# A change to a kernel

A Trainium2 kernel in raw Bass. Each change is traced through the code before it is run; then its result is given, and at the end why.

## The inputs

From the reference program:

~~~python
D_MODEL = 1024
BATCH = 1
SEQ = 512
DEPTH = 2
GRID_W = 64
CTX_LEN = 256
HEAD_DIM = 64
A_HEADS = D_MODEL // 128
A_KV_HEADS = A_HEADS // 4
A_GROUP = A_HEADS // A_KV_HEADS
B_HEADS = D_MODEL // 256
B_VDIM = 2 * HEAD_DIM
A_WIDTH = A_HEADS * HEAD_DIM
B_WIDTH = B_HEADS * B_VDIM
D_MIX = A_WIDTH + B_WIDTH
A_Q = A_HEADS * HEAD_DIM
A_KV = A_KV_HEADS * HEAD_DIM
B_QK = B_HEADS * 2 * HEAD_DIM
B_V = B_HEADS * B_VDIM
COL_SIZES = (A_Q, A_KV, A_KV, B_QK, B_QK, B_V)
D_IN = sum(COL_SIZES)
D_FF = ((8 * D_MODEL // 3 + 127) // 128) * 128
CONV_W = 3
Q_BLOCK = 128
ROPE_THETA = 10000.0
EPS = 1e-6
kernel_name = "hybrid_gqa_diffattn_convffn_dit"
_drawn_inputs = setup_inputs
def setup_inputs(seed: int = 0) -> dict:
    key = jax.random.key(seed)
    ks = jax.random.split(key, 24)
    f32 = jnp.float32
    nrm = lambda k, shape, s: jax.random.normal(k, shape, f32) * s
    return {
        "x": nrm(ks[0], (BATCH, SEQ, D_MODEL), 1.0),
        "c": nrm(ks[1], (BATCH, D_MODEL), 1.0),
        "ctx": nrm(ks[2], (BATCH, CTX_LEN, D_MODEL), 1.0),
        "c_ctx": nrm(ks[3], (D_MODEL,), 1.0),
        "w_ada": nrm(ks[4], (DEPTH, D_MODEL, 6 * D_MODEL), 0.3 * D_MODEL ** -0.5),
        "b_ada": nrm(ks[5], (DEPTH, 6 * D_MODEL), 0.02),
        "g_attn": 1.0 + nrm(ks[6], (DEPTH, D_MODEL), 0.02),
        "w_in": nrm(ks[7], (DEPTH, D_MODEL, D_IN), D_MODEL ** -0.5),
        "g_qa": 1.0 + nrm(ks[8], (DEPTH, HEAD_DIM), 0.02),
        "g_ka": 1.0 + nrm(ks[9], (DEPTH, HEAD_DIM), 0.02),
        "lam_q1": nrm(ks[10], (DEPTH, HEAD_DIM), 0.1),
        "lam_k1": nrm(ks[11], (DEPTH, HEAD_DIM), 0.1),
        "lam_q2": nrm(ks[12], (DEPTH, HEAD_DIM), 0.1),
        "lam_k2": nrm(ks[13], (DEPTH, HEAD_DIM), 0.1),
        "g_sub": 1.0 + nrm(ks[14], (DEPTH, B_VDIM), 0.02),
        "w_o": nrm(ks[15], (DEPTH, D_MIX, D_MODEL), D_MIX ** -0.5),
        "g_ffn": 1.0 + nrm(ks[16], (DEPTH, D_MODEL), 0.02),
        "w_up": nrm(ks[17], (DEPTH, D_MODEL, 2 * D_FF), D_MODEL ** -0.5),
        "conv_w": nrm(ks[18], (DEPTH, CONV_W, 2 * D_FF), CONV_W ** -0.5),
        "conv_b": nrm(ks[19], (DEPTH, 2 * D_FF), 0.02),
        "w_down": nrm(ks[20], (DEPTH, D_FF, D_MODEL), D_FF ** -0.5),
        "g_final": 1.0 + nrm(ks[21], (D_MODEL,), 0.02),
    }
def setup_inputs(seed=0):
    import zlib
    import numpy as np
    out = dict(_drawn_inputs(seed))
    spreads = {}
    factors = {'g_attn': 8.0,
     'g_qa': 8.0,
     'g_ka': 8.0,
     'lam_q1': 8.0,
     'lam_k1': 8.0,
     'lam_q2': 4.483,
     'lam_k2': 3.747,
     'g_sub': 8.0,
     'g_ffn': 8.0,
     'conv_b': 8.0,
     'g_final': 2.742}
    for name, (base, spread) in spreads.items():
        noise = np.random.default_rng([zlib.crc32(name.encode()), seed]).standard_normal(out[name].shape)
        drawn = base * np.exp(spread * noise) if base else spread * noise
        out[name] = __import__('jax').numpy.asarray(drawn.astype(out[name].dtype))
    for name, factor in factors.items():
        out[name] = (out[name] * factor).astype(out[name].dtype)
    return out
~~~

## The kernel

This version passes the check below. Parts that the changes do not touch are left out, as marked.

~~~python
import math
from contextlib import ExitStack
import concourse.bass as bass
from concourse import mybir
D = 1024
DEPTH = 2
SEQ, CTX = 512, 256
TOK = SEQ + CTX
GRID_W = 64
P = 128
HD = 64
KT = D // P
# ... lines 13 to 15 left out
SCALE = HD ** -0.5
N_ADA = 6 * KT
CHUNK = 384
UNIT = 1024
UNIT_K = 2
IN_UNITS = KT // UNIT_K
PARTS = [8, 8, FF_TILES - 16]
# ... lines 23 to 28 stand in the diff
S_BADA = 768
S_GATTN = S_BADA + DEPTH * N_ADA
S_GFFN = S_GATTN + DEPTH * KT
S_GFIN = S_GFFN + DEPTH * KT
S_CONV = S_GFIN + KT
S_GSUB = S_CONV + DEPTH * 2 * FF_TILES * 4
# ... lines 35 to 38 left out
def token_groups(l):
    return [(0, SEQ), (SEQ, TOK)] if l < DEPTH - 1 else [(0, SEQ)]
# ... lines 41 to 53 left out
def chunk_plan():
    plan = []
    for l in range(DEPTH):
        last = l == DEPTH - 1
# ... lines 58 to 102 left out
def attention_plan():
    phases = []
    sid = tid = item_id = 0
    for l in range(DEPTH):
        for p in range(3):
            items = []
            for g, (t0, t1) in enumerate(token_groups(l)):
                keys = range(TOK // P) if g == 0 else range(SEQ // P, TOK // P)
                for h in range(A_HEADS if p == 0 else 2):
                    it = dict(id=item_id, l=l, p=p, g=g, h=h, t0=t0, t1=t1, qt=list(range(t0 // P, t1 // P)),
                              kt=list(keys), maps=1 if p == 0 else 2, first=not items)
                    it["k0"], it["k1"] = keys[0] * P, (keys[-1] + 1) * P
                    it["S"] = []
                    for qi, q in enumerate(it["qt"]):
                        for m in range(it["maps"]):
                            it["S"].append(dict(sid=sid, q=q, qi=qi, m=m, item=it))
                            sid += 1
                    it["T"] = [dict(tid=tid + j, j=j, kt=kt, item=it) for j, kt in enumerate(it["kt"])]
# ... lines 121 to 148 stand in the diff
    f32, f32r, bf16 = mybir.dt.float32, mybir.dt.float32r, mybir.dt.bfloat16
    ALU = mybir.AluOpType
    ACT = mybir.ActivationFunctionType
    AX = mybir.AxisListType
    chunks = chunk_plan()
    phases = attention_plan()
    def chunk_of(l, p, c):
        return chunks[6 * l + 2 * p + c]
    def phase_of(l, p):
        return phases[3 * l + p]
    base = -(-nc.sbuf_base // 64) * 64
    KB = 1024
    R_X = base
    R_H = R_X + 35 * KB
    R_QKV = R_H + 48 * KB
    R_O = R_QKV + 48 * KB
    R_W = R_O + 24 * KB
    R_TAB = R_W + 40 * KB
    R_SMALL = R_TAB + 4 * KB
    at = [R_SMALL]
    def place(name, shape, dt, offset):
        return nc.alloc_sbuf_tensor_at(name, shape, dt, offset=offset)
    def small(name, shape, dt=f32):
        n = 4
        for s in shape[1:]:
            n *= s
        a = place(name, shape, dt, at[0])
# ... lines 176 to 185 stand in the diff
    rope1 = place("rope1", [P, 6, HD], f32, R_X + 28 * KB)
    rope2 = place("rope2", [P, 6, HD], f32, R_X + 28 * KB + 1536)
    roped = place("roped", [P, 2, 6, HD], f32, R_X + 31 * KB)
    c_bc = place("c_bc", [P, 2, D], f32, R_X + 24 * KB)
    sqsum = place("sqsum", [P, TOK], f32, R_X + 32 * KB)
    h_hi = place("h_hi", [P, KT, TOK], f32r, R_H)
    h_lo = place("h_lo", [P, KT, TOK], f32r, R_H + 24 * KB)
    y_sb = place("y_sb", [P, KT, SEQ], f32, R_H)
    osq = place("osq", [P, 2, TOK], f32, R_H)
    dgo = place("dgo", [P, 4, P], f32, R_H + 6 * KB)
    qk = place("qk", [P, 12, TOK], f32r, R_QKV)
    v_hi = place("v_hi", [P, 6, 256], f32r, R_QKV + 36 * KB)
    v_lo = place("v_lo", [P, 6, 256], f32r, R_QKV + 42 * KB)
    oh = place("oh", [P, KT, TOK], f32r, R_QKV)
    ol = place("ol", [P, KT, TOK], f32r, R_QKV + 24 * KB)
    a_hi = place("a_hi", [P, 8, TOK], f32r, R_QKV)
    a_lo = place("a_lo", [P, 8, TOK], f32r, R_QKV + 24 * KB)
    o_sb = place("o_sb", [P, KT, TOK], f32, R_O)
    conv_g = place("conv_g", [P, TOK], f32, R_O)
# ... lines 205 to 207 left out
    ada_b = [place("ada_b0", [P, D], f32, R_TAB), place("ada_b1", [P, D], f32, R_O + 16 * KB)]
    ada_junk = place("ada_junk", [P, D], bf16, R_O + 20 * KB)
    dgn = place("dgn", [P, 4, P], f32, R_O + 22 * KB)
    lamv = place("lamv", [P, DEPTH, 4, HD], f32, R_O + 12 * KB)
    w_raw = place("w_raw", [P, RAW, UNIT], f32, R_W)
    w_hi = place("w_hi", [P, RING, UNIT], f32r, R_W + 8 * KB)
    w_lo = place("w_lo", [P, RING, UNIT], f32r, R_W + 24 * KB)
    tabs = place("tabs", [P, 4, 4, HD], f32, R_TAB)
    sm = small("sm", [P, S_END])
    mod = small("mod", [P, DEPTH, 2, N_ADA])
    ada_sum = small("ada_sum", [P, 2, 4])
    gs1 = small("gs1", [P, 2, KT])
    gs2 = small("gs2", [P, 2, KT])
    eps = small("eps", [P, 1])
    zero = small("zero", [P, 1])
    act_scrap = small("act_scrap", [P, 1])
    lamw = small("lamw", [P, 4])
    nlam = small("nlam", [P, DEPTH])
    gsub = small("gsub", [P, DEPTH])
# ... lines 227 to 233 stand in the diff
    rl = small("rl", [P, 8])
    n_sd = small("n_sd", [P, 24])
    n_r = small("n_r", [P, 24])
    assert at[0] <= nc.sbuf_usable_end, (at[0], nc.sbuf_usable_end)
    ident = sm[:, S_IDENT:S_IDENT + P]
    ones = sm[:, S_ONES:S_ONES + P]
    ctx = ExitStack()
    with ctx:
        ps = ctx.enter_context(nc.psum_tensor("ps", [P, 8, 512], f32))
        def sem(name):
            return ctx.enter_context(nc.semaphore(name))
# ... lines 245 to 267 left out
        bias_done = sem("bias_done")
        exp_done = sem("exp_done")
        recip_done = sem("recip_done")
        scaled_done = sem("scaled_done")
        probs_done = sem("probs_done")
        turned = sem("turned")
        pt_hi_done = sem("pt_hi_done")
        pt_lo_done = sem("pt_lo_done")
        pv_done = sem("pv_done")
        o_done = sem("o_done")
# ... lines 278 to 303 left out
        class Steps:
            def __init__(self, eng, s):
                self.eng, self.s, self.n, self.i, self.per, self.k = eng, s, 0, 0, 0, 0
            def mark(self, ins):
                self.k += 1
                ins.then_inc(self.s, 1)
# ... lines 310 to 400 left out
        def _(pool):
            def split_unit(c, i=0):
                pool.wait_ge(w_hi_done, 4 * i + (c + 1))
                nc.gpsimd.tensor_tensor(w_lo[:, c % RING, :], w_raw[:, c % RAW, :],
                                        w_hi[:, c % RING, :].bitcast(f32), ALU.subtract).then_inc(w_lo_done, 1)
# ... lines 406 to 412 left out
            for l in range(DEPTH):
                for p in range(3):
                    upto = in_unit(l, p, 1) + IN_UNITS + RING
                    units(done, upto)
                    done = upto
                    for kind, s in phase_of(l, p)["order"]:
                        if kind != "S" or s["m"]:
                            continue
# ... lines 421 to 427 stand in the diff
                units(done, upto)
                end = min(unit0(l + 1) + RING, N_UNITS)
                units(upto, end)
                done = end
        scaled_no = {}
        for ph in phases:
            for kind, s in ph["order"]:
                if kind == "S" and s["m"] == 0:
                    scaled_no[s["sid"]] = len(scaled_no) + 1
        comb_no = {}
        for ph in phases:
            for kind, s in ph["order"]:
                if kind == "S" and s["m"] == 1:
                    comb_no[s["sid"]] = len(comb_no) + 1
        def wait_probs(e, it):
            if it["maps"] == 1:
                e.wait_ge(scaled_done, scaled_no[it["S"][-1]["sid"]])
            else:
                e.wait_ge(probs_done, comb_no[it["S"][-1]["sid"]])
        @block.tensor
        def _(pe):
            def spread_stats(s, cols, pieces):
                for k, (bank, col) in enumerate(pieces):
# ... lines 451 to 453 left out
                    nc.tensor.matmul(ps[:, bank, col:col + P], ones, dg[:, (cols + k) % 4, :],
                                     start=True, stop=True).then_inc(spread_done, 1)
            def norm_stats(j):
                groups = norms[j]
                pe.wait_ge(sqsum_done, KT * (j + 1))
                for t in range(n_tiles(groups)):
                    mm = nc.tensor.matmul(ps[:, 5, t:t + 1], sqsum[:, t * P:(t + 1) * P], ones[:, 0:1],
                                          start=True, stop=True)
                mm.then_inc(ss_done, 1)
                spread_stats(("norm", j), 0, [(6 + t // 4, (t % 4) * P) for t in range(n_tiles(groups))])
            def three(out, lhs, rhs, first, last):
                (lh, ll), (rh, rl_) = lhs, rhs
# ... lines 466 to 478 stand in the diff
                                                 ident)
                    mm.then_inc(qk_turned, 1)
            def project(l, p, c):
                ch = chunk_of(l, p, c)
                prev = chunk_of(l, p, 0) if c == 1 else None
                for u in range(IN_UNITS):
                    n = ch["unit"] + u
                    pe.wait_ge(w_lo_done, n + 1)
                    if p == 0 and c == 0:
                        _, hs = norm_counts(2 * l)
                        pe.wait_ge(h_lo_done, hs + 2 * (UNIT_K * u + UNIT_K))
                    for x in ch["tiles"]:
                        t = x["t"]
                        if u == 0:
# ... lines 493 to 501 stand in the diff
                            tok = slice(t * P, (t + 1) * P)
                            col = slice(kk * CHUNK + c0, kk * CHUNK + c1)
                            mm = three(ps[:, t, c0:c1], (h_hi[:, k, tok], h_lo[:, k, tok]),
                                       (w_hi[:, n % RING, col], w_lo[:, n % RING, col]), k == 0, k == KT - 1)
                        if u == IN_UNITS - 1:
                            mm.then_inc(acc_done, 1)
                    if u < IN_UNITS - 1:
# ... lines 509 to 515 stand in the diff
            def attend(l, p):
                ph = phase_of(l, p)
                a, b = chunk_of(l, p, 0), chunk_of(l, p, 1)
                stored_all = [x["groups"][-1][0] + 1 for ch in (a, b) for x in ch["tiles"] if "tile" in x][-1]
                v_all = [x["vn"] + 1 for ch in (a, b) for x in ch["tiles"] if x["v"]][-1]
                pe.wait_ge(qk_stored, stored_all)
                pe.wait_ge(v_lo_done, v_all)
                for kind, s in ph["order"]:
                    it = s["item"]
                    if kind == "S":
                        sid, m = s["sid"], s["m"]
# ... lines 527 to 530 left out
                        if sid >= 2:
                            pe.wait_ge(exp_done, sid - 1)
                        lhs = qk[:, qs, s["q"] * P:(s["q"] + 1) * P]
                        k0 = it["k0"]
                        while k0 < it["k1"]:
                            k1 = min(k0 + 512, it["k1"])
                            at0 = k0 - it["k0"]
                            dst = ps[:, 2 * (sid % 2) + at0 // 512, 0:k1 - k0]
                            nc.tensor.matmul(dst, lhs, qk[:, ks, k0:k1], start=True, stop=False)
                            mm = nc.tensor.matmul(dst, lhs, qk[:, ks + 1, k0:k1], start=False, stop=True)
                            k0 = k1
                        mm.then_inc(scores_done, 1)
                    elif kind == "T":
# ... lines 544 to 565 stand in the diff
                for b in range(B_HEADS):
                    pe.wait_ge(osq_done, sub_sq[l] + b + 1)
                    for t in range(nt):
                        mm = nc.tensor.matmul(ps[:, 5, b * nt + t:b * nt + t + 1], osq[:, b % 2, t * P:(t + 1) * P],
                                              ones[:, 0:1], start=True, stop=True)
                    mm.then_inc(ss_done, 1)
# ... lines 572 to 575 left out
            def feature_unit(c, i, groups, kn, moving, wait_bank):
# ... lines 577 to 580 left out
                for g, (t0, t1) in enumerate(groups):
                    for k in range(kn):
                        col = slice(k * P, (k + 1) * P)
                        mm = three(ps[:, 2 * (c % 4) + g, 0:t1 - t0], (w_hi[:, c % RING, col], w_lo[:, c % RING, col]),
                                   (mh[:, k, t0:t1], ml[:, k, t0:t1]), k == 0, k == kn - 1)
                mm.then_inc(unit_done, 1)
            pe.wait_ge(small_loaded, 32)
            for l in range(DEPTH):
# ... lines 589 to 603 left out
                _, hs = norm_counts(2 * l + 1)
# ... lines 605 to 616 left out
        def _(act):
            A = nc.scalar.activation
            step = Steps(act, act_step)
            def unit_hi(c, i=0):
# ... lines 621 to 624 left out
                A(w_hi[:, c % RING, :], w_raw[:, c % RAW, :], ACT.Copy).then_inc(w_hi_done, 1)
            def stats_sd(s, cols, width, n):
# ... lines 627 to 632 left out
                A(n_sd[:, 0:cols], ps[:, 5, 0:cols], ACT.Sqrt, bias=eps[:, :], scale=1.0 / width).then_inc(sd_done, 1)
            def norm_hi(j):
                groups = norms[j]
                _, hs = norm_counts(j)
# ... lines 637 to 641 left out
                for k in range(KT):
                    for g, (t0, t1) in enumerate(groups):
                        n = hs + k * len(groups) + g
                        act.wait_ge(ht_done, n + 1)
                        A(h_hi[:, k, t0:t1], ht[:, k % 2, t0:t1], ACT.Identity,
                          bias=mod[:, l, g, sh + k:sh + k + 1]).then_inc(h_hi_done, 1)
            def square_x(d, j, groups, i=0):
                T = groups[-1][1]
# ... lines 650 to 652 left out
                A(sqt[:, d % 2, 0:T], x_sb[:, 4 * i + d, 0:T], ACT.Square).then_inc(sq_done, 1)
            def tile_hi(x, l):
                if x["v"]:
                    s0, n = x["v"]
                    act.wait_ge(acc_copied, x["acc"] + 1)
                    if n == 2:
                        src = raw[:, x["t"], s0 * HD:(s0 + 2) * HD].rearrange("p (k d) -> p k d", k=2) \
                            .unsqueeze(2).broadcast_to([P, 2, 2, HD])
                        dst = v_hi[:, x["t"], :].rearrange("p (k a d) -> p k a d", k=2, a=2)
                    else:
                        src = raw[:, x["t"], s0 * HD:(s0 + n) * HD]
                        dst = v_hi[:, x["t"], :]
                    A(dst, src, ACT.Copy).then_inc(v_hi_done, 1)
                if "tile" not in x:
                    return
                b = 0
                i = x["tile"] % 2
                act.wait_ge(rope_done, x["tile"] + 1)
                if x["tile"] >= 2:
                    act.wait_ge(qk_turned, x["prev2"])
# ... lines 673 to 679 stand in the diff
                        ins = A(dst, u.unsqueeze(2).broadcast_to([P, n, 2, HD]), ACT.Copy)
                        b += 2 * n
                    ins.then_inc(split_hi_done, 1)
            def tile_store(x):
                for g, b, m, store in x.get("groups", []):
                    act.wait_ge(qk_turned, g + 1)
                    A(qk[:, store:store + m, x["t"] * P:(x["t"] + 1) * P],
                      ps[:, 6 + g % 2, 0:m * P].rearrange("p (m t) -> p m t", m=m), ACT.Copy).then_inc(qk_stored, 1)
            tiles = [x for ch in chunks for x in ch["tiles"] if "tile" in x]
            for n, x in enumerate(tiles):
                if n >= 2:
                    x["prev2"] = tiles[n - 2]["groups"][-1][0] + 1
            def chunk_copies(ch):
                q, l, p, c = ch["q"], ch["l"], ch["p"], ch["c"]
                for x in ch["tiles"]:
# ... lines 695 to 701 left out
                    elif p > 0 and x["t"] == 0:
                        last = phase_of(l, p - 1)["items"][-1]
                        act.wait_ge(pv_done, last["T"][-1]["tid"] + 1)
                    c0, c1 = x["cols"]
                    A(raw[:, x["t"], c0:c1], ps[:, x["t"], c0:c1], ACT.Copy).then_inc(acc_copied, 1)
                if p == 0:
# ... lines 708 to 710 left out
                    ins = A(rawsq[:, 0:n, :], raw[:, 0:n, :], ACT.Square)
                    if n < len(ch["tiles"]):
                        ins = A(rawsq[:, n:, 0:256], raw[:, n:6, 0:256], ACT.Square)
                    ins.then_inc(raw_squared, 1)
# ... lines 715 to 721 left out
            def project(l, p, c):
# ... lines 723 to 738 left out
                        unit_hi(n + RING)
                        for x in xs:
                            tile_store(x)
                if c == 1:
                    head_sd_step(ch)
                    for x in ch["tiles"]:
# ... lines 745 to 787 stand in the diff
                unit_hi(n)
            act.wait_ge(lam_sum, 1)
            A(lamw[:, :], lamw[:, :], ACT.Exp).then_inc(lam_exp, 1)
            act.wait_ge(x_loaded, 16)
            for d in range(KT):
                square_x(d, 0, norms[0])
            norm_hi(0)
            for l in range(DEPTH):
                groups = token_groups(l)
                T = groups[-1][1]
# ... lines 798 to 801 left out
                last_item = phase_of(l, 2)["items"][-1]
                act.wait_ge(pv_done, last_item["T"][-1]["tid"] + 1)
                if l == 0:
                    act.dma_start(x_sb[:, :, :], x_in).then_inc(x_loaded, 16)
                else:
                    act.wait_ge(x_spilled, 16)
                    act.dma_start(x_sb[:, :, 0:SEQ], x_spill).then_inc(x_loaded, 16)
                act.wait_ge(o_done, last_item["id"] + 1)
                for b in range(B_HEADS):
                    if b >= 2:
                        act.wait_ge(ss_done, 1 + (B_HEADS + 2) * l + b - 1)
                    A(osq[:, b % 2, 0:T], o_sb[:, 4 + b, 0:T], ACT.Square).then_inc(osq_done, 1)
                stats_sd(("sub", l), B_HEADS * n_tiles(groups), B_HEADS * 32, l)
                for k in range(KT):
                    if k >= 4:
                        act.wait_ge(o_normed, sub_sq[l] + k - 3)
                    for g, (t0, t1) in enumerate(groups):
                        A(oh[:, k, t0:t1], o_sb[:, k, t0:t1], ACT.Copy).then_inc(o_hi_done, 1)
# ... lines 820 to 824 left out
                if l == 0:
                    act.wait_ge(c_loaded, 32)
                    A(c_bc[:, :, :], c_bc[:, :, :], ACT.Silu).then_inc(c_ready, 1)
                for part, n in enumerate(PARTS):
                    pair0 = l * FF_TILES + sum(PARTS[:part])
                    A(act_scrap[:, :], sm[:, 0:1], ACT.Silu)
                    def pairs(i, part=part, pair0=pair0, groups=groups, T=T, l=l):
                        for half in range(2):
                            for gv, buf in enumerate((conv_g, conv_v)):
# ... lines 834 to 837 left out
                                for g, (t0, t1) in enumerate(groups):
                                    ins = A(buf[:, t0:t1], ps[:, 2 * (c % 4) + g, 0:t1 - t0], ACT.Identity,
                                            bias=sm[:, bass.ds(8 * i + (wcol + 3), 1)],
                                            scale=sm[:, bass.ds(8 * i + (wcol + 1), 1)])
                                ins.then_inc(conv_started, 1)
                                unit_hi(c + RING, i)
                            act.wait_ge(bank_read, 4 * i + (evac_index(up_unit(l, part) + 2 * half) + 1))
                            A(conv_g[:, 0:T], conv_g[:, 0:T], ACT.Silu).then_inc(silu_done, 1)
                            act.wait_ge(prod_done, 2 * i + (pair0 + half + 1))
                            A(a_hi[:, 2 * i + half, 0:T], conv_g[:, 0:T], ACT.Copy).then_inc(a_hi_done, 1)
# ... lines 848 to 856 left out
                if l == 0:
                    act.wait_ge(bank_read, evac_index(down_unit(0, len(PARTS) - 1) + KT - 1) + 1)
                    act.dma_start(x_spill, x_sb[:, :, 0:SEQ]).then_inc(x_spilled, 16)
# ... lines 860 to 867 left out
        def _(dve):
            V = nc.vector
            step = Steps(dve, dve_step)
            def ada_tile(c, streams, i, dst):
# ... lines 872 to 874 left out
                for s in range(streams):
# ... lines 876 to 878 left out
                    if s == streams - 1:
                        ins.then_inc(ada_used, 1)
# ... lines 881 to 910 left out
            def diag(s, k):
# ... lines 912 to 915 left out
                V.tensor_scalar(dg[:, k % 4, :], ident, n_r[:, k:k + 1], None, ALU.mult).then_inc(diag_done, 1)
            def add_squares(d, j, groups, i=0):
                T = groups[-1][1]
                dve.wait_ge(sq_done, 4 * i + (KT * j + d + 1))
                if not (isinstance(i, int) and d == 0):
                    dve.wait_ge(sqsum_done, KT * j + d)
                    V.tensor_tensor(sqsum[:, 0:T], sqsum[:, 0:T], sqt[:, d % 2, 0:T], ALU.add).then_inc(sqsum_done, 1)
                else:
                    V.tensor_copy(sqsum[:, 0:T], sqt[:, d % 2, 0:T]).then_inc(sqsum_done, 1)
            def norm(j):
# ... lines 926 to 936 left out
                def lo(k, g):
                    t0, t1 = groups[g]
                    dve.wait_ge(h_hi_done, hs + k * len(groups) + g + 1)
                    V.scalar_tensor_tensor(h_lo[:, k, t0:t1], ht[:, k % 2, t0:t1], mod[:, l, g, sh + k:sh + k + 1],
                                           h_hi[:, k, t0:t1].bitcast(f32), ALU.add, ALU.subtract).then_inc(h_lo_done, 1)
                dve.wait_ge(spread_done, stat_base(s) + nt)
                for k in range(KT):
                    for g, (t0, t1) in enumerate(groups):
# ... lines 945 to 951 left out
                        V.scalar_tensor_tensor(dst, x_sb[:, k, t0:t1], scale, ps[:, 6 + g, 0:t1 - t0],
                                               ALU.mult, ALU.mult).then_inc(done, 1)
# ... lines 954 to 959 left out
            def head_norms(ch):
# ... lines 961 to 968 left out
                for n, (a, b, s0, s1) in enumerate(rows):
                    ins = V.tensor_reduce(ssv[:, a:b, s0:s1], sq[:, a:b, s0:s1, :], AX.X, ALU.add)
                    if n == len(rows) - 1:
                        ins.then_inc(head_ss_done, 1)
# ... lines 973 to 975 left out
            def rope_tile(ch, x):
# ... lines 977 to 982 left out
                last = len(x["maps"]) - 1
                for n, (s0, m, kind, _) in enumerate(x["maps"]):
                    src = raw[:, t, s0 * HD:(s0 + m) * HD].rearrange("p (m d) -> p m d", m=m)
# ... lines 986 to 988 left out
                    dst = roped[:, i, s0:s0 + m, :]
                    if t >= SEQ // P:
                        if p == 0:
                            col = (S_GQ if kind == "q" else S_GK) + ch["l"] * HD
                            ins = V.tensor_tensor(dst, src, sm[:, col:col + HD].unsqueeze(1).broadcast_to([P, m, HD]),
                                                  ALU.mult)
                        else:
                            ins = V.tensor_copy(dst, src)
                    else:
# ... lines 998 to 1003 left out
                        step.mark(V.tensor_tensor(r1, src, ct.unsqueeze(1).broadcast_to([P, m, HD]), ALU.mult))
                        sv = src.rearrange("p m (a b d) -> p m a b d", a=2, b=2)
                        tv = st.rearrange("p (a b d) -> p a b d", a=2, b=2)
                        ov = rope2[:, s0:s0 + m, :].rearrange("p m (a b d) -> p m a b d", a=2, b=2)
                        for b in range(2):
                            step.mark(V.tensor_tensor(ov[:, :, :, b, :], sv[:, :, :, 1 - b, :],
                                                      tv[:, :, b, :].unsqueeze(1).broadcast_to([P, m, 2, 16]),
                                                      ALU.mult))
                        step.wait()
                        ins = V.tensor_tensor(dst, r1, rope2[:, s0:s0 + m, :], ALU.add)
                    if n == last:
                        ins.then_inc(rope_done, 1)
                    else:
                        step.mark(ins)
            def tile_lo(x):
                i = x["tile"] % 2
                b = 0
                for n, (s0, m, kind, _) in enumerate(x["maps"]):
# ... lines 1022 to 1028 stand in the diff
                                              u.unsqueeze(2).broadcast_to([P, m, 2, HD]),
                                              split[:, i, b:b + 2 * m:2, :, :], ALU.subtract)
                        b += 2 * m
                    ins.then_inc(split_lo_done, 1)
            def values_lo(x):
                s0, n = x["v"]
                t = x["t"]
                dve.wait_ge(v_hi_done, x["vn"] + 1)
                if n == 2:
                    src = raw[:, t, s0 * HD:(s0 + 2) * HD].rearrange("p (k d) -> p k d", k=2)
                    hv = v_hi[:, t, :].bitcast(f32).rearrange("p (k a d) -> p k a d", k=2, a=2)
                    lv = v_lo[:, t, :].rearrange("p (k a d) -> p k a d", k=2, a=2)
                    for a in range(2):
                        ins = V.tensor_tensor(lv[:, :, a, :], src, hv[:, :, a, :], ALU.subtract)
                else:
                    ins = V.tensor_tensor(v_lo[:, t, :], raw[:, t, s0 * HD:(s0 + n) * HD],
                                          v_hi[:, t, :].bitcast(f32), ALU.subtract)
                ins.then_inc(v_lo_done, 1)
            tiles = [x for ch in chunks for x in ch["tiles"] if "tile" in x]
            for n, x in enumerate(tiles):
                if n >= 2:
                    x["prev2_his"] = tiles[n - 2]["his"]
            def project(l, p, c):
# ... lines 1052 to 1054 left out
                before = None
                for x in ch["tiles"]:
# ... lines 1057 to 1059 left out
                        rope_tile(ch, x)
                    if before:
                        tile_lo(before)
                    before = x if "tile" in x else None
                    if x["v"]:
                        values_lo(x)
# ... lines 1066 to 1072 stand in the diff
                    c = slice(sid % 8, sid % 8 + 1)
                    dve.wait_ge(exp_done, sid + 1)
                    ins = V.reciprocal(ri[:, c], rs[:, c])
                    ins.then_inc(recip_done, 1)
                    if s["m"] == 1:
# ... lines 1078 to 1109 stand in the diff
            for l in range(DEPTH):
                for n in range(2):
                    step(V.tensor_tensor_reduce(ht[:, 0, 0:HD],
                                                lamv[:, l, 2 * n, :], lamv[:, l, 2 * n + 1, :], 1.0, 0.0,
                                                ALU.mult, ALU.add, lamw[:, 2 * l + n:2 * l + n + 1]))
            V.tensor_scalar(gsub[:, 0:1], sm[:, S_GSUB:S_GSUB + 1], 1.0 - LAM_INIT[0], None, ALU.mult) \
                .then_inc(lam_sum, 1)
            step(V.tensor_scalar(gsub[:, 1:2], sm[:, S_GSUB + 1:S_GSUB + 2], 1.0 - LAM_INIT[1], None, ALU.mult))
# ... lines 1118 to 1123 left out
            for l in range(DEPTH):
                step(V.tensor_tensor(nlam[:, l:l + 1], lamw[:, 2 * l + 1:2 * l + 2], lamw[:, 2 * l:2 * l + 1],
                                     ALU.subtract))
                step(V.tensor_scalar(nlam[:, l:l + 1], nlam[:, l:l + 1], -LAM_INIT[l], None, ALU.add))
# ... lines 1128 to 1130 left out
            for l in range(DEPTH):
                groups = token_groups(l)
                T = groups[-1][1]
# ... lines 1134 to 1140 left out
                def o_lo(k):
                    for g, (t0, t1) in enumerate(groups):
                        dve.wait_ge(o_hi_done, sub_oh[l] + k * len(groups) + g + 1)
                        V.tensor_tensor(ol[:, k, t0:t1], o_sb[:, k, t0:t1], oh[:, k, t0:t1].bitcast(f32),
                                        ALU.subtract).then_inc(o_lo_done, 1)
                for b in range(B_HEADS):
# ... lines 1147 to 1149 left out
                    for g, (t0, t1) in enumerate(groups):
                        ins = V.scalar_tensor_tensor(o_sb[:, 4 + b, t0:t1], o_sb[:, 4 + b, t0:t1], gsub[:, l:l + 1],
                                                     ps[:, 6 + g, 0:t1 - t0], ALU.mult, ALU.mult)
                    ins.then_inc(o_normed, 1)
                for k in range(KT):
                    o_lo(k)
                def update(c, gate, i=0, x_col=0):
                    wait_unit(dve, c, i)
                    for g, (t0, t1) in enumerate(groups):
                        xs = x_sb[:, 4 * i + x_col, t0:t1]
                        ins = V.scalar_tensor_tensor(xs, ps[:, 2 * (c % 4) + g, 0:t1 - t0],
                                                     mod[:, l, g, bass.ds(4 * i + (gate + x_col), 1)],
                                                     xs, ALU.mult, ALU.add)
                    ins.then_inc(bank_read, 1)
# ... lines 1164 to 1170 left out
                for part, n in enumerate(PARTS):
                    pair0 = l * FF_TILES + sum(PARTS[:part])
                    ada0 = N_ADA + 2 * sum(PARTS[:part])
                    def pairs(i, part=part, pair0=pair0, l=l, groups=groups, T=T, ada0=ada0):
                        for half in range(2):
                            for gv, buf in enumerate((conv_g, conv_v)):
# ... lines 1177 to 1179 left out
                                for tap in range(2):
# ... lines 1181 to 1190 left out
                                    if tap == 0:
                                        step.wait()
                                ins.then_inc(bank_read, 1)
# ... lines 1194 to 1198 left out
                            V.tensor_tensor(a_lo[:, 2 * i + half, 0:T], conv_g[:, 0:T],
                                            a_hi[:, 2 * i + half, 0:T].bitcast(f32), ALU.subtract).then_inc(a_lo_done, 1)
# ... lines 1201 to 1299 left out
~~~

## The check

Each version is built for the chip and then run in the instruction-level simulator with its race detector on. The run must end, and the outputs must be finite and agree with the reference within bounds. A version can fail by a data race, a semaphore race, a deadlock, NaN or inf, wrong values, a read of memory that it has not written, or a refusal by the build. The simulator fills memory that was never written with NaN and refuses most reads of bytes that still belong to an earlier tile.

## Change 1, to the kernel above

~~~diff
--- before.py
+++ after.py
@@ -23,6 +23,9 @@
 LAYER_UNITS = 6 * IN_UNITS + KT + 2 * FF_TILES + len(PARTS) * KT
 N_UNITS = DEPTH * LAYER_UNITS
 RAW, RING = 2, 4
+PROBS = 8
+TURNS = 3
+LEADS = 4
 LAM_INIT = [0.8 - 0.6 * math.exp(-0.3 * l) for l in range(DEPTH)]
 S_IDENT, S_ONES = 0, 128
 S_COS, S_SIN = 256, 512
@@ -121,28 +124,38 @@
                     tid += len(it["kt"])
                     item_id += 1
                     items.append(it)
-            order = []
-            fronts = [[("S", s) for s in it["S"]] for it in items] + [[]]
-            order += fronts[0]
+            slot = 0
+            users = {}
+            for n, it in enumerate(items):
+                it["slots"], it["freed_by"] = [], []
+                for _ in it["qt"]:
+                    it["slots"].append(slot)
+                    it["freed_by"].append(users.get(slot))
+                    users[slot] = it
+                    slot = (slot + 1) % PROBS
+            ahead, n_front = 0, 0
+            order = [("S", s) for s in items[0]["S"]]
+            n_front = 1
             for i, it in enumerate(items):
                 T = it["T"]
                 back = []
                 for j in range(len(T)):
                     back.append(("T", T[j]))
-                    if j:
-                        back.append(("V", T[j - 1]))
-                back.append(("V", T[-1]))
-                nxt = fronts[i + 1]
-                lead = min(2, len(nxt))
-                order += nxt[:lead]
-                rest = nxt[lead:]
-                a = 0
-                for k, b in enumerate(back):
-                    order.append(b)
-                    while a < len(rest) and a * len(back) < (k + 1) * len(rest):
-                        order.append(rest[a])
-                        a += 1
-                order += rest[a:]
+                    if j >= 2:
+                        back.append(("V", T[j - 2]))
+                back += [("V", x) for x in T[-2:]]
+                upto = i + 2
+                if upto < len(items) and len(items[upto]["S"]) <= 4 and items[upto]["g"] == 1:
+                    upto += 1
+                rest = [("S", s) for x in items[n_front:upto] for s in x["S"]]
+                n_front = max(n_front, min(upto, len(items)))
+                per_t = -(-len(rest) // LEADS)
+                for kind, x in back:
+                    if kind == "T":
+                        order += rest[:per_t]
+                        rest = rest[per_t:]
+                    order.append((kind, x))
+                order += rest
             phases.append(dict(l=l, p=p, items=items, order=order))
     return phases
 def backbone(nc, x_in, cc_in, small_in, lam_in, ada_in, w_in, out, x_spill):
@@ -176,10 +189,11 @@
         at[0] += -(-n // 32) * 32
         return a
     x_sb = place("x_sb", [P, KT, TOK], f32, R_X)
-    p_sb = place("p_sb", [P, 8, TOK], f32, R_X)
+    p_sb = place("p_sb", [P, PROBS, TOK], f32, R_X)
     ptmp = place("ptmp", [P, TOK], f32, R_X + 24 * KB)
-    pt_hi = place("pt_hi", [P, 2, SEQ], f32r, R_X + 27 * KB)
-    pt_lo = place("pt_lo", [P, 2, SEQ], f32r, R_X + 31 * KB)
+    pt_at = [R_X + 27 * KB, R_X + 31 * KB, R_TAB]
+    pt_hi = [place(f"pt_hi{i}", [P, SEQ], f32r, pt_at[i]) for i in range(TURNS)]
+    pt_lo = [place(f"pt_lo{i}", [P, SEQ], f32r, pt_at[i] + 2 * KB) for i in range(TURNS)]
     raw = place("raw", [P, 6, CHUNK], f32, R_X)
     rawsq = place("rawsq", [P, 6, CHUNK], f32, R_X + 9 * KB)
     split = place("split", [P, 2, 10, 2, HD], f32, R_X + 18 * KB)
@@ -227,7 +241,6 @@
     head_ss = small("head_ss", [P, 36])
     head_sd = small("head_sd", [P, 36])
     head_r = small("head_r", [P, 36])
-    mx = small("mx", [P, 8])
     nb = small("nb", [P, 8])
     rs = small("rs", [P, 8])
     ri = small("ri", [P, 8])
@@ -421,7 +434,7 @@
                         it, sid = s["item"], s["sid"]
                         k = it["k1"] - it["k0"]
                         pool.wait_ge(recip_done, sid + 1)
-                        buf = p_sb[:, 4 * (it["id"] % 2) + s["qi"], 0:k]
+                        buf = p_sb[:, it["slots"][s["qi"]], 0:k]
                         nc.gpsimd.tensor_tensor(buf, buf, ri[:, sid % 8:sid % 8 + 1].broadcast_to([P, k]),
                                                 ALU.mult).then_inc(scaled_done, 1)
                 upto = min(up_unit(l, 0) + RING, N_UNITS)
@@ -466,13 +479,17 @@
                 nc.tensor.matmul(out, lh, rh, start=first, stop=False)
                 nc.tensor.matmul(out, lh, rl_, start=False, stop=False)
                 return nc.tensor.matmul(out, ll, rh, start=False, stop=last)
-            def turn_tile(x):
+            def turn_tile(x, last_item=None):
                 if "tile" not in x:
                     return
                 pe.wait_ge(split_lo_done, x["his"])
                 for g, b, m, store in x["groups"]:
                     if g >= 2:
                         pe.wait_ge(qk_stored, g - 1)
+                    if last_item is not None:
+                        pe.wait_ge(pt_lo_done, last_item["T"][-1]["tid"] + 1)
+                        pe.wait_ge(o_done, last_item["id"] + 1)
+                        last_item = None
                     for k in range(m):
                         mm = nc.tensor.transpose(ps[:, 6 + g % 2, k * P:(k + 1) * P],
                                                  split[:, x["tile"] % 2, b + k, :, :].rearrange("p a d -> p (a d)"),
@@ -493,9 +510,9 @@
                             if c == 1:
                                 pe.wait_ge(acc_copied, prev["tiles"][t]["acc"] + 1)
                             elif p > 0 and t == 0:
-                                last = phase_of(l, p - 1)
-                                pe.wait_ge(exp_done, last["items"][-1]["S"][-1]["sid"] + 1)
-                                pe.wait_ge(pt_lo_done, last["items"][-1]["T"][-1]["tid"] + 1)
+                                last = phase_of(l, p - 1)["items"][-1]
+                                pe.wait_ge(exp_done, last["S"][-1]["sid"] + 1)
+                                pe.wait_ge(pt_lo_done, last["T"][-1]["tid"] + 1)
                         c0, c1 = x["cols"]
                         for kk in range(UNIT_K):
                             k = UNIT_K * u + kk
@@ -509,7 +526,7 @@
                         mm.then_inc(unit_done, 1)
                     if prev and u > 0:
                         for x in prev["tiles"][2 * u - 2:2 * u]:
-                            turn_tile(x)
+                            turn_tile(x, phase_of(l, p - 1)["items"][-1] if p > 0 and x["t"] == 0 else None)
                 if c == 1:
                     for x in ch["tiles"]:
                         turn_tile(x)
@@ -544,22 +561,22 @@
                         tid, j = s["tid"], s["j"]
                         if j == 0:
                             wait_probs(pe, it)
-                        if tid >= 2:
-                            pe.wait_ge(pt_lo_done, tid - 1)
+                        if tid >= TURNS:
+                            pe.wait_ge(pt_lo_done, tid - TURNS + 1)
                         for qi in range(len(it["qt"])):
-                            mm = nc.tensor.transpose(ps[:, 4 + tid % 2, qi * P:(qi + 1) * P],
-                                                     p_sb[:, 4 * (it["id"] % 2) + qi, j * P:(j + 1) * P], ident)
+                            mm = nc.tensor.transpose(ps[:, 4 + tid % TURNS, qi * P:(qi + 1) * P],
+                                                     p_sb[:, it["slots"][qi], j * P:(j + 1) * P], ident)
                         mm.then_inc(turned, 1)
                     else:
                         tid, j = s["tid"], s["j"]
                         nq = it["t1"] - it["t0"]
-                        if j == 0 and it["id"] >= 2:
-                            pe.wait_ge(o_done, it["id"] - 1)
+                        if j == 0 and it["id"] >= 1:
+                            pe.wait_ge(o_done, it["id"])
                         pe.wait_ge(pt_lo_done, tid + 1)
                         vc = slice(P * (it["h"] // (A_HEADS // A_KV)), P * (it["h"] // (A_HEADS // A_KV)) + P) \
                             if p == 0 else slice(P * it["h"], P * it["h"] + P)
-                        mm = three(ps[:, 6 + it["id"] % 2, 0:nq], (v_hi[:, s["kt"], vc], v_lo[:, s["kt"], vc]),
-                                   (pt_hi[:, tid % 2, 0:nq], pt_lo[:, tid % 2, 0:nq]), j == 0, j == len(it["T"]) - 1)
+                        mm = three(ps[:, 7, 0:nq], (v_hi[:, s["kt"], vc], v_lo[:, s["kt"], vc]),
+                                   (pt_hi[tid % TURNS][:, 0:nq], pt_lo[tid % TURNS][:, 0:nq]), j == 0, j == len(it["T"]) - 1)
                         mm.then_inc(pv_done, 1)
             def sub_stats(l):
                 nt = n_tiles(token_groups(l))
@@ -673,7 +690,7 @@
                 for s0, n, kind, _ in x["maps"]:
                     u = roped[:, i, s0:s0 + n, :]
                     if kind == "q":
-                        ins = A(split[:, i, b:b + n, 0, :].bitcast(f32r), u, ACT.Copy)
+                        ins = A(split[:, i, b:b + n, 0, :].bitcast(f32r), u, ACT.Copy, scale=SCALE)
                         b += n
                     else:
                         dst = split[:, i, b:b + 2 * n:2, :, :].bitcast(f32r)
@@ -745,43 +762,52 @@
                         tile_hi(x, l)
                         tile_store(x)
             def attend(l, p):
+                waiting = []
+                def exponentials(s):
+                    it, sid, m = s["item"], s["sid"], s["m"]
+                    k = it["k1"] - it["k0"]
+                    act.wait_ge(bias_done, sid + 1)
+                    if m == 0:
+                        dst = p_sb[:, it["slots"][s["qi"]], 0:k]
+                        before = it["freed_by"][s["qi"]]
+                        if before:
+                            act.wait_ge(turned, before["T"][-1]["tid"] + 1)
+                    else:
+                        dst = ptmp[:, 0:k]
+                        if comb_no[sid] > 1:
+                            act.wait_ge(probs_done, comb_no[sid] - 1)
+                    src = ps[:, 2 * (sid % 2):2 * (sid % 2) + 2, :].rearrange("p a b -> p (a b)")[:, 0:k]
+                    A(dst, src, ACT.Exp, bias=nb[:, sid % 8:sid % 8 + 1],
+                      accum_out=rs[:, sid % 8:sid % 8 + 1]).then_inc(exp_done, 1)
                 for kind, s in phase_of(l, p)["order"]:
                     it = s["item"]
                     if kind == "S":
-                        sid, m = s["sid"], s["m"]
-                        k = it["k1"] - it["k0"]
-                        act.wait_ge(bias_done, sid + 1)
-                        if m == 0:
-                            dst = p_sb[:, 4 * (it["id"] % 2) + s["qi"], 0:k]
-                            if s["qi"] == 0 and it["id"] >= 2:
-                                act.wait_ge(turned, it["prev2"])
-                        else:
-                            dst = ptmp[:, 0:k]
-                            if comb_no[sid] > 1:
-                                act.wait_ge(probs_done, comb_no[sid] - 1)
-                        src = ps[:, 2 * (sid % 2):2 * (sid % 2) + 2, :].rearrange("p a b -> p (a b)")[:, 0:k]
-                        A(dst, src, ACT.Exp, bias=nb[:, sid % 8:sid % 8 + 1], scale=SCALE,
-                          accum_out=rs[:, sid % 8:sid % 8 + 1]).then_inc(exp_done, 1)
+                        while waiting:
+                            exponentials(waiting.pop(0))
+                        waiting.append(s)
                     elif kind == "T":
-                        tid, j = s["tid"], s["j"]
+                        if s["j"] == 0:
+                            while waiting and waiting[0]["item"] is it:
+                                exponentials(waiting.pop(0))
+                        tid = s["tid"]
                         nq = it["t1"] - it["t0"]
                         act.wait_ge(turned, tid + 1)
-                        if tid >= 2:
-                            act.wait_ge(pv_done, tid - 1)
-                        A(pt_hi[:, tid % 2, 0:nq], ps[:, 4 + tid % 2, 0:nq], ACT.Copy).then_inc(pt_hi_done, 1)
+                        if tid >= TURNS:
+                            act.wait_ge(pv_done, tid - TURNS + 1)
+                        A(pt_hi[tid % TURNS][:, 0:nq], ps[:, 4 + tid % TURNS, 0:nq], ACT.Copy).then_inc(pt_hi_done, 1)
+                        while waiting:
+                            exponentials(waiting.pop(0))
                     elif s["j"] == len(it["T"]) - 1:
+                        while waiting:
+                            exponentials(waiting.pop(0))
                         act.wait_ge(pv_done, s["tid"] + 1)
                         nq = it["t1"] - it["t0"]
-                        bank = ps[:, 6 + it["id"] % 2, 0:nq]
                         if p == 0:
                             r = slice(HD * (it["h"] % 2), HD * (it["h"] % 2) + HD)
-                            A(o_sb[r, it["h"] // 2, it["t0"]:it["t1"]], bank[r, :], ACT.Copy).then_inc(o_done, 1)
+                            A(o_sb[r, it["h"] // 2, it["t0"]:it["t1"]], ps[r, 7, 0:nq], ACT.Copy).then_inc(o_done, 1)
                         else:
-                            A(o_sb[:, 4 + 2 * (p - 1) + it["h"], it["t0"]:it["t1"]], bank, ACT.Copy).then_inc(o_done, 1)
-            all_items = [it for ph in phases for it in ph["items"]]
-            for n, it in enumerate(all_items):
-                if n >= 2:
-                    it["prev2"] = all_items[n - 2]["T"][-1]["tid"] + 1
+                            A(o_sb[:, 4 + 2 * (p - 1) + it["h"], it["t0"]:it["t1"]], ps[:, 7, 0:nq], ACT.Copy) \
+                                .then_inc(o_done, 1)
             act.wait_ge(c_loaded, 16)
             A(c_bc[:, :, :], c_bc[:, :, :], ACT.Silu).then_inc(c_ready, 1)
             for n in range(RING):
@@ -1022,7 +1048,8 @@
                     dve.wait_ge(split_hi_done, x["his"] - len(x["maps"]) + n + 1)
                     u = roped[:, i, s0:s0 + m, :]
                     if kind == "q":
-                        ins = V.tensor_tensor(split[:, i, b:b + m, 1, :], u, split[:, i, b:b + m, 0, :], ALU.subtract)
+                        ins = V.scalar_tensor_tensor(split[:, i, b:b + m, 1, :], u, SCALE, split[:, i, b:b + m, 0, :],
+                                                     ALU.mult, ALU.subtract)
                         b += m
                     else:
                         ins = V.tensor_tensor(split[:, i, b + 1:b + 2 * m:2, :, :],
@@ -1066,7 +1093,6 @@
                 if before:
                     tile_lo(before)
             def attend(l, p):
-                pending = []
                 def finish(s):
                     it, sid = s["item"], s["sid"]
                     k = it["k1"] - it["k0"]
@@ -1078,32 +1104,41 @@
                         dve.wait_ge(recip_done, sid + 1)
                         step(V.tensor_scalar(rl[:, c], ri[:, c], nlam[:, l:l + 1], None, ALU.mult))
                         dve.wait_ge(scaled_done, scaled_no[sid - 1])
-                        buf = p_sb[:, 4 * (it["id"] % 2) + s["qi"], 0:k]
+                        buf = p_sb[:, it["slots"][s["qi"]], 0:k]
                         V.scalar_tensor_tensor(buf, ptmp[:, 0:k], rl[:, c], buf, ALU.mult, ALU.add) \
                             .then_inc(probs_done, 1)
+                def pt_rest(s):
+                    tid = s["tid"]
+                    nq = s["item"]["t1"] - s["item"]["t0"]
+                    dve.wait_ge(pt_hi_done, tid + 1)
+                    V.tensor_tensor(pt_lo[tid % TURNS][:, 0:nq], ps[:, 4 + tid % TURNS, 0:nq],
+                                    pt_hi[tid % TURNS][:, 0:nq].bitcast(f32), ALU.subtract).then_inc(pt_lo_done, 1)
+                sums, rests = [], []
                 for kind, s in phase_of(l, p)["order"]:
                     it = s["item"]
                     if kind == "S":
                         sid = s["sid"]
                         k = it["k1"] - it["k0"]
-                        c = slice(sid % 8, sid % 8 + 1)
                         dve.wait_ge(scores_done, sid + 1)
                         src = ps[:, 2 * (sid % 2):2 * (sid % 2) + 2, :].rearrange("p a b -> p (a b)")[:, 0:k]
-                        step(V.tensor_reduce(mx[:, c], src, AX.X, ALU.max))
-                        V.tensor_scalar(nb[:, c], mx[:, c], -SCALE, None, ALU.mult).then_inc(bias_done, 1)
-                        for r in pending:
-                            finish(r)
-                        pending = [s]
+                        V.tensor_reduce(nb[:, sid % 8:sid % 8 + 1], src, AX.X, ALU.max, negate=True) \
+                            .then_inc(bias_done, 1)
+                        while rests:
+                            pt_rest(rests.pop(0))
+                        while sums:
+                            finish(sums.pop(0)[0])
+                        sums.append([s, 0])
                     elif kind == "T":
-                        if pending and pending[0]["item"] is it:
-                            finish(pending.pop())
-                        tid = s["tid"]
-                        nq = it["t1"] - it["t0"]
-                        dve.wait_ge(pt_hi_done, tid + 1)
-                        V.tensor_tensor(pt_lo[:, tid % 2, 0:nq], ps[:, 4 + tid % 2, 0:nq],
-                                        pt_hi[:, tid % 2, 0:nq].bitcast(f32), ALU.subtract).then_inc(pt_lo_done, 1)
-                for r in pending:
-                    finish(r)
+                        while sums and (sums[0][0]["item"] is it or sums[0][1]):
+                            finish(sums.pop(0)[0])
+                        for r in sums:
+                            r[1] += 1
+                        while rests:
+                            pt_rest(rests.pop(0))
+                        rests.append(s)
+                    elif rests and rests[0] is s:
+                        pt_rest(rests.pop(0))
+                assert not sums and not rests
             step.mark(V.memset(eps[:, :], EPS))
             V.memset(zero[:, :], 0.0).then_inc(a_lo_done, 1)
             dve.wait_ge(small_loaded, 32)
~~~

### Trace

1. Hunks in order.
   - Constants: `PROBS = 8`, `TURNS = 3`, `LEADS = 4`.
   - `attention_plan`: per-phase probability slots (`slots`, `freed_by`) and a new order of S, T and V.
   - Buffers: `p_sb` by slot; `pt_hi`/`pt_lo` become three separate tiles, the third at `R_TAB`; `mx` removed.
   - Pool: slot index in the scaling.
   - PE: `turn_tile` gains waits on `pt_lo_done` and `o_done`; T uses banks 4, 5, 6; V uses bank 7 only; `o_done` wait tightened.
   - ACT: `SCALE` folded into the q split; exponentials deferred through `waiting`; slot reuse gated by `turned`.
   - DVE: q low part with `SCALE`; `nb` from a negated max reduce; deferred `finish` and `pt_rest`.

2. Bytes. `p_sb` is 8·768·4 = 24 KiB, R_X to R_X+24. `ptmp` ends at 27. Pair 0 is at 27–29 and 29–31, pair 1 at 31–33 and 33–35, inside the 35 KiB region. Pair 2 fills `R_TAB`, 4 KiB, exactly. That region is also `tabs` (4·4·64·4 = 4096 bytes) and `ada_b0`. The first pair-2 write in an attention follows `turned`, and PE enters `attend` only after `qk_stored` reached `stored_all`, which is downstream of `rope_done`. So RoPE reads in that projection are over. The lines that write `tabs`, and the waits of the `ada_b0` load, are left out; nothing is concluded from them.

3. Scaling. q high is the rounding of SCALE·u, and q low is SCALE·u − high. The exponent then loses `scale=SCALE`, and the bias is −max of already scaled scores. SCALE is 1/8, a power of two, so the values agree. The negated reduce writes `nb` directly, so the removed `step` between `mx` and `nb` has nothing left to order.

4. PSUM: T in 4–6, V in 7, scores in 0–3. Does T on bank 6 meet the earlier `turn_tile` output? `pe.wait_ge(qk_stored, stored_all)` precedes every T. In the other direction, a tile at t = 0 with p > 0 waits for the last item's `pt_lo_done` and `o_done`. Reuse of a T bank: `pe.wait_ge(pt_lo_done, tid - TURNS + 1)` at tid 3 asks for 1, which is the low part of tid 0. Bank 7: V at j = 0 of item n asks `o_done` ≥ n, so items 0..n−1 have been copied out. These close.

5. Turn-buffer reuse: ACT for tid waits `pv_done` ≥ tid−2, the V of tid−3. In the order, T3 of an item follows V0, and V0 was queued after T2, so the V needed is always ahead of the T. No cycle here by itself.

6. Now the plan. Does any S land before the T that frees its slot? For layer 0, p = 0 there are `A_HEADS` = 8 heads and two groups: items 0–7 have g = 0, four query tiles, six key tiles; items 8–15 have g = 1, two query tiles, two key tiles. Slots: item 0 takes 0–3, item 1 takes 4–7, and so on; item 6 takes 0–3, item 7 takes 4–7, item 8 takes 0 and 1. So `freed_by` of item 8 is item 6 for both query tiles.

7. First trip, i = 0: `upto` = 2; items[2] has g = 0, so no extension; rest is item 1's four S, `per_t` = 1. Item 1 uses slots 4–7, which have no earlier user, so ACT has no `turned` wait. i = 1 places item 2, freed by item 0, whose T all precede in the order. Middle trips behave the same: item i+1's slots were freed by item i−1.

8. Trip i = 6: `upto` = 8. The test `len(items[upto]["S"]) <= 4 and items[upto]["g"] == 1` holds for item 8 (two S), so `upto` = 9. `n_front` is 7 after i = 5. Rest is S7_0..S7_3, S8_0, S8_1: six, `per_t` = 2. The order becomes: S7_0 S7_1 T0 S7_2 S7_3 T1 S8_0 S8_1 T2 V0 T3 V1 T4 V2 T5 V3 V4 V5, all T and V being item 6's.

9. ACT on this order. At S8_0 it flushes S7_3 and appends S8_0. At S8_1 it runs `while waiting: exponentials(waiting.pop(0))`, that is the exponential of S8_0. There `before` is item 6, so `act.wait_ge(turned, before["T"][-1]["tid"] + 1)` waits for T5 of item 6. This stands in ACT's stream ahead of the `pt_hi` copy of T2.

10. Can PE reach T5 without ACT? S8_1 needs the exponential of S7_3, which was flushed. T2 needs the low part of the tid three before, an earlier item's, finished. V0 needs the low part of T0: DVE issued it at S7_2. T3 needs the same. V1 needs the low part of T1: DVE at S8_0 does the max, then `pt_rest(T1)`, whose `pt_hi` ACT issued at T1, before the block. T4 needs the low part of T1, present. Then comes V2, with `pe.wait_ge(pt_lo_done, tid + 1)` for T2. The low part of T2 waits for `pt_hi_done` of T2, which ACT issues only after its blocked exponential. T5 stands behind V2 in PE's stream.

11. The ring: ACT waits for PE's T5; PE waits at V2 for DVE's low part of T2; DVE waits on ACT (it is stopped even earlier, at S8_1, in `finish(S8_0)` on `exp_done`). Could some engine slip past? A `wait_ge` in one engine's stream holds what follows it; the Trainium skill gives TensorE only a pull-ahead of weight loads, with matmuls in program order, and ScalarE and VectorE strict FIFO. T5 is a transpose, itself a matmul. The ring is independent of timing.

12. Remaining places. The `assert not sums and not rests` holds by the event rules: an item's own T0 drains its sums, and its last V drains the last T. Pool's scaling only adds waits on `recip_done`. With p > 0, two g = 0 items take 0–3 and 4–7, and the first g = 1 item, with four S, would again be pulled in at i = 0, with slots 0 and 1 freed by item 0: the same pattern, but later.

13. Weighing: no printed race or value fault is met earlier; phase 0 of layer 0 stops in item 6. The forecast is a deadlock, certain on every schedule, from item 8's early scores needing a slot that item 6 has not finished reading.

Verdict before the run: it deadlocks (chance of passing: 3 in 100).

### Result

The version deadlocked.

~~~text
DeadlockException: Deadlock detected!
simulate(): machine quiescent with 66 timeline(s) still parked — deadlock:
  core 0 I-12694: parked on SemWait { wait: SyncWait { sync_type: semaphore, id: 126, ant_name: Some("exp_done"), wait_mode: sem_ge_imm, wait_value: Some(33), wait_reg: None }, receive_overhead_ns: 7 }
  core 0 I-16016: parked on SemWait { wait: SyncWait { sync_type: semaphore, id: 110, ant_name: Some("w_lo_done"), wait_mode: sem_ge_reg, wait_value: None, wait_reg: Some("SP_tmp_237") }, receive_overhead_ns: 0 }
  core 0 I-2112: parked on SemWait { wait: SyncWait { sync_type: semaphore, id: 132, ant_name: Some("pt_lo_done"), wait_mode: sem_ge_imm, wait_value: Some(39), wait_reg: None }, receive_overhead_ns: 29 }
[cut]
~~~

## Trying a fix

Step 8 places item 8 too early. `exp_done` 33 is its sid 32, whose ACT wait step 9 describes; `pt_lo_done` 39 is tid 38, T2 of item 6, step 10's V2. The pull-ahead must refuse an item whose slots the current item still holds.

~~~diff
--- before.py
+++ after.py
@@ -146,5 +146,6 @@
                 back += [("V", x) for x in T[-2:]]
                 upto = i + 2
-                if upto < len(items) and len(items[upto]["S"]) <= 4 and items[upto]["g"] == 1:
+                if upto < len(items) and len(items[upto]["S"]) <= 4 and items[upto]["g"] == 1 \
+                        and all(x is not it for x in items[upto]["freed_by"]):
                     upto += 1
                 rest = [("S", s) for x in items[n_front:upto] for s in x["S"]]
~~~

Item 8 now enters at i = 7, after all T of item 6. In phases with p > 0, item 2 enters at i = 1 with item 3, both freed by item 0. Every slot wait then points backwards in the order, and later pull-aheads remain. Slots, banks and counts keep their layout. The main remaining risk is the third pair at `R_TAB` against the left-out `ada_b0` loads, which the deadlock may have hidden. Chance of passing: 77 in 100.

The patched version passed the check.

The run confirms that no ring is left in the simulated order, and it met no fault at `R_TAB`; the patched version was not run on a chip. "In phases with p > 0, item 2 enters at i = 1 with item 3" holds in layer 0 only: layer 1 has two items. The patch cures the fault and gives up three early pulls, all in layer 0: item 8 with p = 0, and item 2 with p = 1 and with p = 2. Deferring those exponentials on ACT alone is not another place: DVE still stops at S8_1, in `finish(S8_0)` on `exp_done`, ahead of the low part of T2.

## Why change 1 failed

The rule, from the code: a wait in one engine's stream holds all that follows it. An exponential that refills a slot may therefore wait only for transposes that PE can reach without any work that ACT has queued behind that exponential. The wait of item 8 broke this, since T5 of item 6 stands behind V2, and V2 needs the `pt_hi` copy of T2. Placing all the transposes that free a slot earlier in the plan's order, as the patch does, is enough, though not the only way.

Before the change, `p_sb` was used by item parity and one item's S at most was placed among another's T and V. A slot's previous user was two items back, with all its T already in the order.

A chip would hang too (not run): these are real semaphore waits, and the Trainium skill makes ScalarE and VectorE strict FIFO and keeps matmuls in program order.

The trace in hindsight. The forecast was right, and steps 8 to 11 decided it. Step 9 is false in "At S8_0 it flushes S7_3": the T branch empties `waiting` after its copy, so S7_3's exponential is issued at T1 and `waiting` is empty at S8_0. Step 12 is loose in "only adds waits on `recip_done`": that wait stood already, and the hunk changes only the slot index. Step 12's second ring, for p > 0, was never reached by the failing run; in the patched version item 2 is not pulled in at i = 0, since item 0 is in its `freed_by`. Step 2 left the `tabs` and `ada_b0` waits open on left-out lines; the patched version ran with the third pair at `R_TAB` and no fault was reported there.

To carry over. When a change moves work ahead of the item in progress, check for each moved access whether the buffer it takes is freed by that same item, and whether the engine that would wait also has to feed that item.
